# A change to a kernel

A Trainium2 kernel in Tile for eight cores. Each change is traced through the code before it is run; then its result is given, and at the end why.

## The inputs

From the reference program:

~~~python
D_MODEL = 1024
BATCH = 1
SEQ = 1024
DEPTH = 2
N_A_LAYERS = DEPTH // 2
N_B_LAYERS = DEPTH - N_A_LAYERS
GLA_HEADS = 4
GLA_DK = D_MODEL // 2
GLA_DV = D_MODEL
GLA_HK = GLA_DK // GLA_HEADS
GLA_HV = GLA_DV // GLA_HEADS
GLA_GATE_RANK = 16
GLA_GATE_NORM = 16.0
GLA_CHUNK = 64
DIFF_HEADS = 8
DIFF_HD = D_MODEL // (2 * DIFF_HEADS)
DIFF_VD = 2 * DIFF_HD
DIFF_QK = DIFF_HEADS * 2 * DIFF_HD
DIFF_V = DIFF_HEADS * DIFF_VD
Q_BLOCK = 128
ROPE_THETA = 10000.0
D_FF = 2816
CONV_WIDTH = 3
EPS = 1e-6
kernel_name = 'yoco_gla_diffattn_convffn'
_drawn_inputs = setup_float32
def setup_float32(seed: int = 0) -> dict:
    key = jax.random.key(0)
    ks = jax.random.split(key, 24)
    def nrm(k, shape, scale):
        return jax.random.normal(k, shape, jnp.float32) * scale
    def gain(k, shape):
        return 1.0 + 0.02 * jax.random.normal(k, shape, jnp.float32)
    D = D_MODEL
    return {
        'x': nrm(ks[0], (BATCH, SEQ, D), 1.0),
        'attn_norm_w': gain(ks[1], (DEPTH, D)),
        'ffn_norm_w': gain(ks[2], (DEPTH, D)),
        'gla_w_qkvg': nrm(ks[3], (N_A_LAYERS, D, 2 * GLA_DK + 2 * GLA_DV), D ** -0.5),
        'gla_w_gk1': nrm(ks[4], (N_A_LAYERS, D, GLA_GATE_RANK), D ** -0.5),
        'gla_w_gk2': nrm(ks[5], (N_A_LAYERS, GLA_GATE_RANK, GLA_DK), GLA_GATE_RANK ** -0.5),
        'gla_b_gk': nrm(ks[6], (N_A_LAYERS, GLA_DK), 0.1),
        'gla_onorm_w': gain(ks[7], (N_A_LAYERS, GLA_HV)),
        'gla_w_o': nrm(ks[8], (N_A_LAYERS, GLA_DV, D), GLA_DV ** -0.5),
        'kv_norm_w': gain(ks[9], (D,)),
        'w_kv': nrm(ks[10], (D, DIFF_QK + DIFF_V), D ** -0.5),
        'diff_w_q': nrm(ks[11], (N_B_LAYERS, D, DIFF_QK), D ** -0.5),
        'diff_lambda': nrm(ks[12], (N_B_LAYERS, 4, DIFF_HD), 0.1),
        'diff_subln_w': gain(ks[13], (N_B_LAYERS, DIFF_VD)),
        'diff_w_o': nrm(ks[14], (N_B_LAYERS, DIFF_V, D), DIFF_V ** -0.5),
        'ffn_w_in': nrm(ks[15], (DEPTH, D, 2 * D_FF), D ** -0.5),
        'ffn_conv_w': nrm(ks[16], (DEPTH, CONV_WIDTH, 2 * D_FF), CONV_WIDTH ** -0.5),
        'ffn_conv_b': nrm(ks[17], (DEPTH, 2 * D_FF), 0.02),
        'ffn_w_out': nrm(ks[18], (DEPTH, D_FF, D), D_FF ** -0.5),
        'final_norm_w': gain(ks[19], (D,)),
    }
def setup_float32(seed=0):
    import zlib
    import numpy as np
    out = dict(_drawn_inputs(seed))
    spreads = {}
    factors = {'ffn_norm_w': 2.716,
     'gla_onorm_w': 3.798,
     'kv_norm_w': 3.954,
     'diff_subln_w': 5.78,
     'final_norm_w': 2.83}
    for name, (base, spread) in spreads.items():
        noise = np.random.default_rng([zlib.crc32(name.encode()), seed]).standard_normal(out[name].shape)
        drawn = base * np.exp(spread * noise) if base else spread * noise
        out[name] = __import__('jax').numpy.asarray(drawn.astype(out[name].dtype))
    for name, factor in factors.items():
        out[name] = (out[name] * factor).astype(out[name].dtype)
    return out
def setup_inputs():
    return {k: jnp.asarray(v).astype(jnp.bfloat16) for k, v in setup_float32(0).items()}
~~~

## The kernel

This version passes the check below.

~~~python
import math
from contextlib import ExitStack
import ml_dtypes
import numpy as np
import concourse.bass as bass
from concourse import mybir
from concourse.libnrt import PhysicalAddress, get_dma_mask_from_physical, logical_to_physical_core_id
BF = mybir.dt.bfloat16
F32 = mybir.dt.float32
FR = mybir.dt.float32r
HF = mybir.dt.float16
ACTF = mybir.ActivationFunctionType
ALU = mybir.AluOpType
AX = mybir.AxisListType
G8 = [list(range(8))]
S = 1024
FF = 2816
FC = 352
TM = (128, 128, 96)
EPS = 1e-6
LAM_INIT = 0.8 - 0.6 * math.exp(-0.3 * 1)
NEG = -1e30
PIECES = ((0, 1), (1, 2), (2, 4), (4, 8))
def input_shard_spec():
    return {
        "x": (None, ("core_a", "core_b", "hbm"), None),
        "gla_w_gk2": (None, None, ("core_a", "core_b")),
        "gla_b_gk": (None, ("core_a", "core_b")),
        "gla_onorm_w": (None, "hbm"),
        "diff_w_q": (None, None, ("core_a", "core_b", "hbm")),
    }
def _consts():
    bf = ml_dtypes.bfloat16
    ident = np.eye(128, dtype=np.float32)
    negones = -np.ones((128, 128), np.float32)
    q = np.arange(128)
    mask_qk = np.where(q[None, :] > q[:, None], NEG, 0.0)
    mask_kq = mask_qk.T.copy()
    perm = np.zeros((128, 128), np.float32)
    for m in range(128):
        if m % 64 < 32:
            perm[m + 32, m] = -1.0
        else:
            perm[m - 32, m] = 1.0
    gmask = (q[:, None] <= q[None, :]).astype(np.float32)
    cm = np.concatenate([ident, negones, mask_qk, mask_kq, perm, gmask], axis=1).astype(bf)
    pos = np.arange(S, dtype=np.float32)
    inv = (10000.0 ** (-np.arange(0, 64, 2, dtype=np.float32) / 64)).astype(np.float32)
    f = pos[:, None] * inv[None, :]
    emb = np.concatenate([f, f, f, f], axis=-1)
    rope = np.concatenate([np.cos(emb).T, np.sin(emb).T], axis=1).astype(np.float32)
    return np.ascontiguousarray(cm), np.ascontiguousarray(rope)
def kernel(tc, ins, outs):
    nc = tc.nc
    with nc.allow_low_precision(reason="bf16 activations"), ExitStack() as es:
        with tc.manual_schedule(engines={mybir.EngineType.PE}):
            _body(tc, nc, ins, outs[0], es)
def _body(tc, nc, ins, out, es):
    pid = nc.sync.partition_id()
    cm_np, rope_np = _consts()
    cm_d = nc.inline_tensor(cm_np, name="cm_const")
    rope_d = nc.inline_tensor(rope_np, name="rope_const")
    V, A, P, T = nc.vector, nc.scalar, nc.gpsimd, nc.tensor
    A.preload_act_table_set("softplus")
    wp = es.enter_context(tc.tile_pool(name="wp", bufs=1))
    act = es.enter_context(tc.tile_pool(name="act", bufs=1))
    def after(dma, ins_):
        tc.add_manual_dep(dma.ins, ins_.ins.name,
                          mybir.DependencyInfo(mybir.DependencyClass.Sync, mybir.DependencyReason.DATA),
                          reason="pace load")
    def kview(ap):
        return ap.rearrange("(k p) n -> p k n", p=128)
    x_own = wp.tile([128, 1024], BF, name="x_own")
    nc.sync.dma_start(out=x_own[:], in_=ins["x"][0])
    cm = wp.tile([128, cm_np.shape[1]], BF, name="cm")
    nattn = wp.tile([128, 1024], BF, name="nattn")
    A.dma_start(out=nattn[:], in_=ins["attn_norm_w"][0:1, :].to_broadcast([128, 1024]))
    A.dma_start(out=cm[:, 0:128], in_=cm_d[:, 0:128])
    ident = cm[:, 0:128]
    negones = cm[:, 128:256]
    mask_qk = cm[:, 256:384]
    mask_kq = cm[:, 384:512]
    perm = cm[:, 512:640]
    gmask = cm[:, 640:768]
    wq_d = kview(ins["gla_w_qkvg"][0])
    hoff = (pid >> 1) * 128
    wvg = wp.tile([128, 8, 144], BF, name="wvg")
    wraw = wp.tile([128, 3, 8, 128], BF, name="wraw", tag="wqkv")
    nc.sync.dma_start(out=wvg[:, :, 128:144], in_=kview(ins["gla_w_gk1"][0]))
    nc.sync.dma_start(out=wvg[:, :, 0:128], in_=wq_d[:, :, bass.ds(pid * 128 + 1024, 128)])
    rows = wp.tile([19, 128], BF, name="rows")
    wgk2 = wp.tile([16, 128], BF, name="wgk2")
    nc.sync.dma_start(out=rows[8:9, :], in_=ins["gla_b_gk"][:, :])
    nc.sync.dma_start(out=rows[9:10, :], in_=ins["gla_onorm_w"][:, :])
    nc.sync.dma_start(out=rows[10:11, :], in_=ins["diff_subln_w"][:, :])
    nc.sync.dma_start(out=rows[0:8, :], in_=ins["attn_norm_w"][1:2, :].rearrange("l (k p) -> (l k) p", p=128))
    nc.sync.dma_start(out=rows[11:19, :], in_=ins["kv_norm_w"][:].rearrange("(k p) -> k p", p=128))
    nc.sync.dma_start(out=wgk2[:], in_=ins["gla_w_gk2"][0])
    def load_wo(src, dep=None):
        t = wp.tile([128, 8, 1024], BF, name="wo", tag="wo", bufs=1)
        v = kview(src)
        for j in range(4):
            d = nc.sync.dma_start(out=t[:, 2 * j:2 * j + 2], in_=v[:, 2 * j:2 * j + 2])
            if dep is not None:
                after(d, dep)
        return t
    def load_win(l, dep=None):
        t = wp.tile([128, 8, 2 * FC], BF, name="win", tag="win", bufs=1)
        v = kview(ins["ffn_w_in"][l])
        for j in range(2):
            for half in (1, 0):
                d = nc.sync.dma_start(out=t[:, 4 * j:4 * j + 4, half * FC:(half + 1) * FC],
                                      in_=v[:, 4 * j:4 * j + 4, bass.ds(pid * FC + half * FF, FC)])
                if dep is not None:
                    after(d, dep)
        return t
    def load_wout(l, deps=(None, None, None)):
        t = wp.tile([128, 3, 8, 1024], BF, name="wout", tag="wout", bufs=1)
        v = ins["ffn_w_out"][l].rearrange("(r q) n -> q r n", q=FC)
        def piece(j, dep=None):
            m = TM[j]
            for r in range(4):
                d = nc.sync.dma_start(out=t[0:m, j, 2 * r:2 * r + 2], in_=v[j * 128:j * 128 + m, 2 * r:2 * r + 2])
                if dep is not None:
                    after(d, dep)
        return t, piece
    crow = wp.tile([8, 2, FC], BF, name="crow")
    nrows = wp.tile([128, 2, 1024], BF, name="nrows")
    def gla_loads(dep):
        after(nc.sync.dma_start(out=wraw[:, 1], in_=wq_d[:, :, bass.ds(hoff + 512, 128)]), dep)
        after(nc.sync.dma_start(out=wraw[:, 0], in_=wq_d[:, :, bass.ds(hoff, 128)]), dep)
        after(nc.sync.dma_start(out=wraw[:, 2], in_=wq_d[:, :, bass.ds(pid * 128 + 2048, 128)]), dep)
        after(nc.sync.dma_start(out=cm[:, 128:], in_=cm_d[:, 128:]), dep)
        wo = load_wo(ins["gla_w_o"][0], dep)
        for half in range(2):
            c0 = pid * FC + half * FF
            after(nc.sync.dma_start(out=crow[0:6, half, :],
                                    in_=ins["ffn_conv_w"][:, :, bass.ds(c0, FC)].rearrange("l j c -> (l j) c")), dep)
            after(nc.sync.dma_start(out=crow[6:8, half, :], in_=ins["ffn_conv_b"][:, bass.ds(c0, FC)]), dep)
        after(nc.sync.dma_start(out=nrows[:], in_=ins["ffn_norm_w"][:, :].unsqueeze(0).to_broadcast([128, 2, 1024])), dep)
        return wo, load_win(0, dep)
    wz = wp.tile([128, 512], BF, name="wz")
    V.memset(wz[:], 0.0)
    def warm(ps_ap, n, rhs=None):
        for _ in range(n):
            T.matmul(ps_ap, wz[:, 0:128], wz[:] if rhs is None else rhs, start=True, stop=True)
    def small(name, w=1, dt=F32):
        return act.tile([128, w], dt, name=name, tag="small%d" % w, bufs=8 if w < 16 else 1)
    def f4(name, shape=(128, 1024), dt=F32):
        return act.tile(list(shape), dt, name=name, tag="f4", bufs=7)
    def b2(name, shape=(128, 1024)):
        return act.tile(list(shape), BF, name=name, tag="b2", bufs=7)
    mhalf = wp.tile([128, 8], F32, name="mhalf")
    P.memset(mhalf[:], -0.5)
    epsc = wp.tile([128, 8], F32, name="epsc")
    P.memset(epsc[:], EPS)
    identr = wp.tile([128, 128], FR, name="identr")
    ones_col = wp.tile([128, 1], BF, name="ones_col")
    V.memset(ones_col[:], 1.0)
    mark = {}
    def halves(h):
        return [x[:] for x in h] if isinstance(h, list) else [h[:, 0:512], h[:, 512:1024]]
    def rstd_halves(h, dummy=None, mid=(2, 4), then=None):
        ss = small("ss", 2)
        for half in range(2):
            junk = b2("junk")
            A.activation(junk[:, 0:512], halves(h)[half], ACTF.Square, scale=1.0 / 32,
                         accum_out=ss[:, half:half + 1])
            if half == 0:
                V.tensor_scalar(ss[:, 0:1], ss[:, 0:1], EPS, None, ALU.add)
            if dummy is not None:
                warm(dummy, mid[half], junk[:, 0:512])
        if then is not None:
            then()
        r = small("r")
        P.tensor_add(r[:], ss[:, 0:1], ss[:, 1:2])
        P.tensor_tensor(r[:], r[:], mhalf[:, 0:1], ALU.pow)
        return r
    def residual(hp):
        h = act.tile([128, 1024], FR, name="h", tag="h", bufs=2)
        for half in range(2):
            A.copy(h[:, half * 512:half * 512 + 512], hp[half][:])
        return h
    def norm_allgather(h, w, dummy, pX, tail=3, pre=2, mid=(2, 2), pieces=PIECES):
        hw = f4("hw", dt=FR)
        rd = act.tile([128, 128], FR, name="rd", bufs=1)
        mine = act.tile([128, 8, 128], HF, name="mine", tag="b2", bufs=7)
        every = act.tile([128, 8, 8, 128], HF, name="every", tag="big", bufs=2)
        def weighted(half):
            hs = slice(half * 512, half * 512 + 512)
            if w is None:
                V.tensor_copy(hw[:, hs], halves(h)[half])
            else:
                V.tensor_mul(hw[:, hs], halves(h)[half], w[:, hs])
        if pre:
            warm(dummy, pre)
        with tc.manual_schedule(engines={mybir.EngineType.DVE}):
            weighted(0)
            r = rstd_halves(h, dummy, mid, lambda: weighted(1))
            V.tensor_scalar(rd[:], ident, r[:], None, ALU.mult)
        with tc.collective(replica_groups=G8, shared_outs=[every[:]], sems=len(pieces)) as cc:
            tps = []
            for n, (a, b) in enumerate(pieces):
                again = n == 2 and pieces is PIECES
                tp = tps[0] if again else pX("tp", (128, 4, 128))
                tps.append(tp)
                o = 2 if again else 0
                for k in range(a, b):
                    T.matmul(tp[:, k - a + o, :], hw[:, k * 128:(k + 1) * 128], rd[:], start=True, stop=True)
                js = slice(a, b)
                mark["mine"] = (V.tensor_copy if n % 2 == 0 else A.copy)(mine[:, js], tp[:, o:o + b - a, :])
                inc = cc.remote_dma_broadcast_einops(every[:, :, js, :], mine[:, js, :], remote_sem=cc.sems[n],
                                                     repeat="R p k t -> S p R k t")
                cc.wait_inc(cc.sems[n], inc, acquire=[every[:, :, js, :]])
        if tail:
            warm(dummy, tail)
        return every
    def mm_group(tiles, every, halves_last=False):
        first = None
        for j, (a, b) in enumerate(PIECES):
            pairs = [(x, half) for x in tiles for half in range(2)]
            if j == len(PIECES) - 1 and halves_last:
                pairs = [(x, half) for half in range(2) for x in tiles]
            for (psum, w, m), half in pairs:
                for k in range(a, b):
                    i = T.matmul(psum[0:m, half * 512:(half + 1) * 512], w[:, k, :],
                                 every[:, half * 4:(half + 1) * 4, k, :], start=(k == 0), stop=(k == 7))
                    if j == len(PIECES) - 1 and first is None:
                        first = i
        return first
    ps_es = ExitStack()
    ps = ps_es.enter_context(tc.tile_pool(name="ps0", bufs=1, space=bass.MemoryType.PSUM))
    def pA(name, shape=(128, 512), dt=F32):
        return ps.tile(list(shape), dt, name=name, tag="A", bufs=8)
    pB = pA
    vec = wp.tile([128, 19], F32, name="vec")
    cvec = wp.tile([128, 2, 3, 8], F32, name="cvec")
    nbgk = wp.tile([128, 1], F32, name="nbgk")
    def hsl(half):
        return slice(half * 512, half * 512 + 512)
    vt = act.tile([128, 8, 144], BF, name="vt")
    rmask = f4("rmask")
    dec = act.tile([128, 16], F32, name="dec")
    dk = act.tile([128, 8, 2], F32, name="dk")
    stb = act.tile([128, 8, 128], BF, name="stb")
    pay = act.tile([128, 8, 65], F32, name="pay", tag="hT0", bufs=1)
    payb = pay[:].bitcast(BF)
    bd = b2("bd", (128, 8, 128))
    with tc.manual_schedule(engines={mybir.EngineType.DVE, mybir.EngineType.Activation, mybir.EngineType.Pool}):
        kp = [pA("kp") for _ in range(2)]
        qp = [pA("qp") for _ in range(2)]
        warm(kp[0][:], 8)
        P.memset(rmask[:], 1.0)
        P.memset(rmask[:].rearrange("p (n c) -> p n c", c=64)[:, :, 0:1], 0.0)
        pieces0 = ((0, 2), (2, 4), (4, 6), (6, 8))
        every = norm_allgather(x_own, nattn, kp[0][:], pA, tail=0, pre=0, mid=(2, 2), pieces=pieces0)
        wo0, win0 = gla_loads(mark["mine"])
        vpb = pA("vpb", (128, 19), BF)
        T.transpose(vpb[:], rows[:], ident[0:19, 0:19])
        V.tensor_copy(vec[:], vpb[:])
        V.tensor_scalar(nbgk[:], vec[:, 8:9], -1.0, None, ALU.mult)
        V.tensor_copy(identr[:], ident)
        warm(kp[0][:], 6)
        t1 = b2("t1")
        k_in = b2("k_in")
        k_end = b2("k_end")
        q_in = b2("q_in")
        q_in2 = b2("q_in2")
        sp = f4("sp")
        bcum = f4("bcum")
        eb = f4("eb")
        enb = f4("enb")
        st = act.tile([128, 8, 128], F32, name="st", tag="big", bufs=2)
        vps = [pA("vps", (128, 3, 144)) for _ in range(3)]
        def v_mm(i, a, b):
            for k in range(a, b):
                m = T.matmul(vps[i // 3][:, i % 3, :], every[:, i, k, :], wvg[:, k, :],
                             start=(k == 0 and i % 3 == 0), stop=(k == 7 and (i % 3 == 2 or i == 7)),
                             skip_group_check=True)
            return m
        def proj(psum, c, half, a, b):
            for k in range(a, b):
                T.matmul(psum[half][:], wraw[:, c, k, :], every[:, half * 4:(half + 1) * 4, k, :],
                         start=(k == 0), stop=(k == 7))
        def vcopy(eng, g, lo, hi):
            n = 3 if g < 2 else 2
            (eng.copy if eng is A else eng.tensor_copy)(vt[:, 3 * g:3 * g + n, lo:hi], vps[g][:, 0:n, lo:hi])
        def gate_t1(g):
            t1p = pB("t1p", (128, 512), BF)
            for i in range(4):
                T.transpose(t1p[0:16, i * 128:(i + 1) * 128], vt[:, 4 * g + i, 128:144], ident)
            V.tensor_copy(t1[0:16, hsl(g)], t1p[0:16, :])
        def gate_z(g):
            z = pB("z", (128, 512))
            T.matmul(z[:], wgk2[:], t1[0:16, hsl(g)], start=True, stop=True)
            A.activation(sp[:, hsl(g)], z[:], ACTF.Softplus, scale=-1.0, bias=nbgk[:])
        def scan(g):
            V.tensor_tensor_scan(bcum[:, hsl(g)], rmask[:, hsl(g)], sp[:, hsl(g)], 0.0, ALU.mult, ALU.add)
        for a, b in pieces0[:-1]:
            for i in range(8):
                v_mm(i, a, b)
        a, b = pieces0[-1]
        for i in range(8):
            v_mm(i, a, b)
            if i in (2, 5, 7):
                vcopy(V, i // 3, 128, 144)
                vcopy(A, i // 3, 0, 128)
        proj(kp, 1, 0, 0, 2)
        gate_t1(0)
        gate_t1(1)
        proj(kp, 1, 0, 2, 5)
        gate_z(0)
        gate_z(1)
        scan(0)
        scan(1)
        proj(kp, 1, 0, 5, 8)
        proj(kp, 1, 1, 0, 8)
        proj(qp, 0, 0, 0, 8)
        proj(qp, 0, 1, 0, 8)
        bl = bcum[:].rearrange("p (n c) -> p n c", c=64)[:, :, 63]
        A.activation(dec[:], bl, ACTF.Exp, scale=-1.0 / 16)
        A.activation(dk[:, :, 1], dec[:].rearrange("p (i o) -> p i o", o=2)[:, :, 1], ACTF.Copy)
        d2 = dec[:].rearrange("p (i o) -> p i o", o=2)
        V.tensor_mul(dk[:, :, 0], d2[:, :, 0], d2[:, :, 1])
        for half in range(2):
            A.activation(enb[:, hsl(half)], bcum[:, hsl(half)], ACTF.Exp, scale=1.0 / 16)
            A.activation(eb[:, hsl(half)], bcum[:, hsl(half)], ACTF.Exp, scale=-1.0 / 16)
        def kend(half, eng):
            hs = hsl(half)
            eng.tensor_mul(k_end[:, hs].rearrange("p (n c) -> p n c", c=64),
                         k_in[:, hs].rearrange("p (n c) -> p n c", c=64),
                         dk[:, 4 * half:4 * half + 4, :].rearrange("p i o -> p (i o)").unsqueeze(2).to_broadcast([128, 8, 64]))
        def qpart(half, part=None):
            hs = hsl(half)
            def v4(ap):
                return ap[:, hs].rearrange("p (i o c) -> p i o c", o=2, c=64)
            for o in range(2):
                if part not in (None, o):
                    continue
                V.scalar_tensor_tensor(v4(q_in2 if o == 0 else q_in)[:, :, o, :],
                                       qp[half][:].rearrange("p (i o c) -> p i o c", o=2, c=64)[:, :, o, :], 128.0 ** -0.5,
                                       v4(eb)[:, :, o, :], ALU.mult, ALU.mult)
            if part in (None, 2):
                P.tensor_mul(v4(q_in2)[:, :, 1, :], v4(q_in)[:, :, 1, :],
                         dec[:, 8 * half:8 * half + 8].rearrange("p (i o) -> p i o", o=2)[:, :, 0:1]
                         .to_broadcast([128, 4, 64]))
        def ke_xpose(half):
            tp = pB("ketp", (128, 4, 128), BF)
            for j in range(4):
                i = 4 * half + j
                T.transpose(tp[:, j, :], k_end[:, i * 128:(i + 1) * 128], ident)
            A.copy(keT[:, 4 * half:4 * half + 4], tp[:])
        def scores(half):
            sps = pB("sps", (128, 4, 128))
            for j in range(4):
                t0 = (4 * half + j) * 128
                T.matmul(sps[0:64, j, :], k_in[:, t0:t0 + 64], q_in2[:, t0:t0 + 128], start=True, stop=True)
                T.matmul(sps[64:128, j, 0:64], k_in[:, t0 + 64:t0 + 128], q_in2[:, t0:t0 + 64], start=True, stop=True)
                T.matmul(sps[64:128, j, 64:128], k_in[:, t0 + 64:t0 + 128], q_in[:, t0 + 64:t0 + 128], start=True, stop=True)
            return sps
        def mask(half, sps):
            bs = slice(4 * half, 4 * half + 4)
            V.tensor_mul(bd[:, bs, :], sps[:], gmask.unsqueeze(1).to_broadcast([128, 4, 128]))
        def contrib(half):
            cps = pB("cps", (128, 4, 128))
            for j in range(4):
                i = 4 * half + j
                if i < 7:
                    T.matmul(cps[:, j, :], keT[:, i, :], vt[:, i, 0:128], start=True, stop=True)
            return cps
        def state(half, j, cps):
            i = 4 * half + j
            if i == 0:
                V.tensor_copy(st[:, 1, :], cps[:, 0, :])
            else:
                V.scalar_tensor_tensor(st[:, i + 1, :], st[:, i, :], dk[:, i, 0:1], cps[:, j, :], ALU.mult, ALU.add)
            A.copy(stb[:, i + 1, :], st[:, i + 1, :])
        def gates_out(half):
            A.activation(gr[:, hsl(half)], gp[half][:], ACTF.Silu)
        def out_half(half, dummy):
            op = pA("op")
            for j in range(4):
                i = 4 * half + j
                T.matmul(op[:, j * 128:(j + 1) * 128], vt[:, i, 0:128], bd[:, i, :], start=True, stop=(i == 0))
                if i > 0:
                    T.matmul(op[:, j * 128:(j + 1) * 128], stb[:, i, :], q_in2[:, i * 128:(i + 1) * 128],
                             start=False, stop=True)
            hs = hsl(half)
            A.activation(sq[:, hs], op[:], ACTF.Square)
            V.scalar_tensor_tensor(payb[:, 4 * half:4 * half + 4, 0:128], op[:].rearrange("p (s t) -> p s t", t=128),
                                   vec[:, 9:10], gr[:, hs].rearrange("p (s t) -> p s t", t=128), ALU.mult, ALU.mult)
            return dummy
        def out_ss(half, dummy):
            ssp = pB("ssp", (128, 4))
            warm(dummy[:], 2)
            for j in range(4):
                i = 4 * half + j
                T.matmul(ssp[:, j:j + 1], sq[:, i * 128:(i + 1) * 128], ones_col[:], start=True, stop=True)
            V.tensor_copy(pay[:, 4 * half:4 * half + 4, 64:65], ssp[:].unsqueeze(2))
        for half in range(2):
            V.tensor_mul(k_in[:, hsl(half)], kp[half][:], enb[:, hsl(half)])
            kend(half, V if half == 0 else P)
        gr = f4("gr")
        sq = b2("sq")
        keT = b2("keT", (128, 8, 128))
        gp = [pA("gp"), pA("gp")]
        def g_mm(half, ks):
            for k in ks:
                T.matmul(gp[half][:], wraw[:, 2, k, :], every[:, half * 4:(half + 1) * 4, k, :],
                         start=(k == 0), stop=(k == 7))
        g_mm(0, range(8))
        ke_xpose(0)
        g_mm(1, range(0, 4))
        c0 = contrib(0)
        qpart(0)
        ke_xpose(1)
        s0 = scores(0)
        g_mm(1, range(4, 8))
        gates_out(0)
        state(0, 0, c0)
        qpart(1, 0)
        state(0, 1, c0)
        qpart(1, 1)
        state(0, 2, c0)
        qpart(1, 2)
        state(0, 3, c0)
        c1 = contrib(1)
        s1 = scores(1)
        state(1, 0, c1)
        mask(0, s0)
        state(1, 1, c1)
        mask(1, s1)
        state(1, 2, c1)
        gates_out(1)
        wps0 = pA("wps")
        out_half(0, wps0)
        warm(wps0[:], 2)
        out_half(1, wps0)
        out_ss(0, wps0)
        out_ss(1, wps0)
        warm(wps0[:], 7)
    wout0, wout0_piece = load_wout(0)
    ps_es.close()
    ps_es = ExitStack()
    ps = ps_es.enter_context(tc.tile_pool(name="ps0b", bufs=1, space=bass.MemoryType.PSUM, reuse_waits="tile"))
    def pA(name, shape=(128, 512), dt=F32):
        return ps.tile(list(shape), dt, name=name, tag="A", bufs=8)
    ys = [pA("y") for _ in range(6)]
    h1p = [pA("h1p") for _ in range(2)]
    warm(ys[0][:], 4)
    rx = act.tile([128, 8, 65], F32, name="rx", tag="hx0", bufs=1)
    with tc.collective(replica_groups=G8, shared_outs=[rx[:]], sems=1) as cc:
        inc = cc.remote_dma_broadcast_einops(rx[:], pay[:], remote_sem=cc.sems[0], rearrange="R p S f -> S p R f")
        cc.wait_inc(cc.sems[0], inc, acquire=[rx[:]])
    cvp = h1p[0][:].bitcast(BF)[:, 0:48].rearrange("p (a b c) -> p a b c", a=2, b=3)
    for half in range(2):
        for t in range(3):
            T.transpose(cvp[0:TM[t], half, t, :], crow[:, half, t * 128:t * 128 + TM[t]], ident[0:8, 0:8])
    V.tensor_copy(cvec[:, :, 0:2], cvp[:, :, 0:2])
    V.tensor_copy(cvec[0:96, :, 2], cvp[0:96, :, 2])
    rxb = rx[:].bitcast(BF)
    s4 = small("s4", 4)
    dgs = f4("dgs", (128, 4, 128), FR)
    ysb = act.tile([128, 4, 1024], FR, name="ysb", tag="big", bufs=2)
    ssr = rx[:, :, 64].rearrange("p (h o) -> p h o", o=2)
    with tc.manual_schedule(engines={mybir.EngineType.DVE, mybir.EngineType.Activation}):
        V.tensor_add(s4[:], ssr[:, :, 0], ssr[:, :, 1])
        V.tensor_scalar(s4[:], s4[:], 1.0 / 256, EPS, ALU.mult, ALU.add)
        P.tensor_tensor(s4[:], s4[:], mhalf[:, 0:4], ALU.pow)
        for h in range(4):
            for half in range(2):
                n = 2 * h + half
                if n >= 6:
                    ys.append(pA("y"))
                hs = slice(half * 512, half * 512 + 512)
                for kk in range(2):
                    i = T.matmul(ys[n][:], rxb[:, 2 * h + kk, 0:128], wo0[:, 2 * h + kk, hs], start=(kk == 0),
                                 stop=(kk == 1))
                    if n == 0 and kk == 0:
                        wout0_piece(0, i)
                (V.tensor_copy if half else A.copy)(ysb[:, h, hs], ys[n][:])
            if h == 1:
                V.tensor_mul(dgs[:], ident.unsqueeze(1).to_broadcast([128, 4, 128]),
                             s4[:].unsqueeze(2).to_broadcast([128, 4, 128]))
        for half in range(2):
            hs = slice(half * 512, half * 512 + 512)
            T.matmul(h1p[half][:], ident, x_own[:, hs], start=True, stop=False)
        for h in range(4):
            for half in range(2):
                hs = slice(half * 512, half * 512 + 512)
                T.matmul(h1p[half][:], dgs[:, h, :], ysb[:, h, hs], start=False, stop=(h == 3))
    ps_es.close()
    ps_es = ExitStack()
    ps = ps_es.enter_context(tc.tile_pool(name="ps0c", bufs=1, space=bass.MemoryType.PSUM, reuse_waits="tile"))
    def pA(name, shape=(128, 1024), dt=F32):
        return ps.tile(list(shape), dt, name=name, tag="A", bufs=4)
    def ffn(l, h, win, load_out, mid=None):
        first = pA("up")
        every = norm_allgather(h, nrows[:, l], first[:, 0:512], pA)
        h = residual(h)
        hT = [act.tile([128, 8, 128], BF, name="hT%d" % t, tag="hT%d" % t, bufs=1) for t in range(3)]
        P.memset(hT[2][TM[2]:128], 0.0)
        hx = [act.tile([128, 8, 128], BF, name="hx%d" % t, tag="hx%d" % t, bufs=1) for t in range(3)]
        ups = {}
        def up(half, t):
            ups[half, t] = first if (half, t) == (1, 0) else pA("up")
            c0 = half * FC + t * 128
            return ups[half, t], win[:, :, c0:c0 + TM[t]], TM[t]
        def cv(half, kind, t):
            return cvec[0:TM[t], half, t, (6 + l if kind == 3 else 3 * l + kind):(6 + l if kind == 3 else 3 * l + kind) + 1]
        gs = {}
        def conv(half, t, n=1):
            u = ups[half, t]
            m = TM[t]
            c = f4("c")
            if half == 1:
                gs[t] = f4("g")
            w = 1024 // n
            for b in range(n):
                lo, hi = b * w, (b + 1) * w
                A.activation(c[0:m, lo:hi], u[0:m, lo:hi], ACTF.Identity, bias=cv(half, 3, t), scale=cv(half, 2, t))
                for d in (1, 2):
                    l0 = max(lo, d)
                    V.scalar_tensor_tensor(c[0:m, l0:hi], u[0:m, l0 - d:hi - d], cv(half, 2 - d, t), c[0:m, l0:hi],
                                           ALU.mult, ALU.add)
                if half == 1:
                    A.activation(gs[t][0:m, lo:hi], c[0:m, lo:hi], ACTF.Silu)
                else:
                    V.tensor_mul(hT[t][0:m].rearrange("p a b -> p (a b)")[:, lo:hi], c[0:m, lo:hi], gs[t][0:m, lo:hi])
        def send(t):
            with tc.collective(replica_groups=G8, shared_outs=[hx[t][:]], sems=1) as cc:
                inc = cc.remote_dma_broadcast_einops(hx[t][:], hT[t][:], remote_sem=cc.sems[0],
                                                     rearrange="R p S f -> S p R f")
                cc.wait_inc(cc.sems[0], inc, acquire=[hx[t][:]])
        got = mm_group([up(1, 0), up(0, 0), up(1, 1)], every)
        wout = load_out(got)
        conv(1, 0)
        conv(0, 0)
        send(0)
        conv(1, 1)
        mm_group([up(0, 1)], every)
        conv(0, 1)
        send(1)
        mm_group([up(1, 2)], every)
        conv(1, 2)
        mm_group([up(0, 2)], every)
        conv(0, 2, n=2)
        send(2)
        yp = [pA("yp", (128, 512)) for _ in range(2)]
        warm(yp[0][:], 3)
        for half in range(2):
            T.matmul(yp[half][:], identr[:], h[:, half * 512:half * 512 + 512], start=True, stop=False)
        def out_mm(t, r, half):
            hs = slice(half * 512, half * 512 + 512)
            return T.matmul(yp[half][:], hx[t][0:TM[t], r, :], wout[0:TM[t], t, r, hs], start=False,
                            stop=(t == 2 and r == 7))
        for t in range(2):
            for r in range(8):
                for half in range(2):
                    out_mm(t, r, half)
        for half in range(2):
            hs = slice(half * 512, half * 512 + 512)
            for r in range(8):
                i = out_mm(2, r, half)
                if mid is not None and r == 0 and half == 0:
                    mid(i)
        return yp
    wkvq = wp.tile([128, 3, 8, 128], BF, name="wkvq", tag="wqkv")
    rope = []
    lamp = wp.tile([128, 4, 64], BF, name="lamp")
    def ffn0_loads(dep):
        wout0_piece(1, dep)
        wout0_piece(2, dep)
        wkv_d = kview(ins["w_kv"])
        after(nc.sync.dma_start(out=wkvq[:, 0], in_=wkv_d[:, :, bass.ds(pid * 128, 128)]), dep)
        after(nc.sync.dma_start(out=wkvq[:, 1], in_=wkv_d[:, :, bass.ds(pid * 128 + 1024, 128)]), dep)
        after(nc.sync.dma_start(out=wkvq[:, 2], in_=kview(ins["diff_w_q"][0])), dep)
        after(nc.sync.dma_start(out=lamp[:], in_=ins["diff_lambda"][0].unsqueeze(0).to_broadcast([128, 4, 64])), dep)
        return wout0
    def rope_loads(dep):
        for a in range(2):
            rope.append(f4("rope"))
            after(nc.sync.dma_start(out=rope[a][:], in_=rope_d[:, a * 1024:(a + 1) * 1024]), dep)
    h2 = ffn(0, h1p, win0, ffn0_loads, rope_loads)
    for k in range(8):
        P.tensor_scalar(wkvq[:, 0, k], wkvq[:, 0, k], vec[:, 11 + k:12 + k], 1.0, ALU.mult, ALU.mult)
        P.tensor_scalar(wkvq[:, 1, k], wkvq[:, 1, k], vec[:, 11 + k:12 + k], 1.0, ALU.mult, ALU.mult)
        P.tensor_scalar(wkvq[:, 2, k], wkvq[:, 2, k], vec[:, k:k + 1], 1.0, ALU.mult, ALU.mult)
    ps_es.close()
    ps_es = ExitStack()
    ps = ps_es.enter_context(tc.tile_pool(name="psq", bufs=1, space=bass.MemoryType.PSUM, reuse_waits="tile"))
    def pB(name, shape=(128, 512), dt=F32):
        return ps.tile(list(shape), dt, name=name, tag="B", bufs=4)
    first_b = pB("first_b")
    warm(first_b[:], 1)
    kps = [ps.tile([128, 512], F32, name="kps", tag="A", bufs=4) for _ in range(2)]
    qps = [ps.tile([128, 512], F32, name="qps", tag="A", bufs=4) for _ in range(2)]
    every = norm_allgather(h2, None, kps[0][:], pB)
    h2 = residual(h2)
    got = None
    raws, t1s = {}, {}
    def raw(p, scale, half):
        raws[half, scale] = b2("raw")
        A.activation(raws[half, scale][:, 0:512], p[half][:], ACTF.Copy, scale=scale)
    def qk_mm(p, c, half, a, b):
        for k in range(a, b):
            i = T.matmul(p[half][:], wkvq[:, c, k, :], every[:, half * 4:(half + 1) * 4, k, :],
                         start=(k == 0), stop=(k == 7))
        return i
    def rot_mm(scale, half, rot):
        T.matmul(rot[:], perm, raws[half, scale][:, 0:512], start=True, stop=True)
        return rot
    for j, (a, b) in enumerate(PIECES[:-1]):
        for half in range(2):
            qk_mm(kps, 0, half, a, b)
            qk_mm(qps, 2, half, a, b)
    a, b = PIECES[-1]
    got = qk_mm(kps, 0, 0, a, b)
    qk_mm(qps, 2, 0, a, b)
    raw(kps, 1.0, 0)
    raw(qps, 0.125, 0)
    qk_mm(kps, 0, 1, a, b)
    rots0 = [rot_mm(1.0, 0, pB("rot")), None]
    qk_mm(qps, 2, 1, a, b)
    rots0[1] = rot_mm(0.125, 0, pB("rot"))
    wo1 = load_wo(ins["diff_w_o"][0], got)
    win1 = load_win(1, got)
    wout1, wout1_piece = load_wout(1)
    for j in range(3):
        wout1_piece(j, got)
    fnw = wp.tile([128, 1024], BF, name="fnw")
    after(nc.sync.dma_start(out=fnw[:], in_=ins["final_norm_w"][:].unsqueeze(0).to_broadcast([128, 1024])), got)
    lprod = small("lprod", 128)
    V.tensor_mul(lprod[:].rearrange("p (a b) -> p a b", a=2), lamp[:, 0::2, :], lamp[:, 1::2, :])
    lsum = small("lsum", 2)
    V.tensor_reduce(lsum[:], lprod[:].rearrange("p (a b) -> p a b", a=2), AX.X, ALU.add)
    lexp = small("lexp", 2)
    A.activation(lexp[:], lsum[:], ACTF.Exp)
    nlam = wp.tile([128, 1], F32, name="nlam")
    V.tensor_sub(nlam[:], lexp[:, 1:2], lexp[:, 0:1])
    V.tensor_scalar(nlam[:], nlam[:], -LAM_INIT, None, ALU.add)
    subw = wp.tile([128, 1], F32, name="subw")
    V.tensor_scalar(subw[:], vec[:, 10:11], 1.0 - LAM_INIT, None, ALU.mult)
    kT = act.tile([128, 1024], BF, name="kT", tag="hT0", bufs=1)
    qT = act.tile([128, 1024], BF, name="qT", tag="hT2", bufs=1)
    vext = act.tile([128, 8, 129], BF, name="vext", tag="hx2", bufs=1)
    pay2 = act.tile([128, 8, 128], BF, name="pay2", tag="hT1", bufs=1)
    order = [1, 0, 2, 3, 4, 5, 6, 7]
    hand = {mybir.EngineType.DVE, mybir.EngineType.Activation, mybir.EngineType.Pool}
    vt4 = [None, None]
    def rope_a(p, scale, half):
        hs = slice(half * 512, half * 512 + 512)
        t1s[half, scale] = f4("rt1")
        V.scalar_tensor_tensor(t1s[half, scale][:, 0:512], p, scale, rope[0][:, hs], ALU.mult, ALU.mult)
    def rope_b(scale, half, rot):
        hs = slice(half * 512, half * 512 + 512)
        V.tensor_mul(t1s[half, scale][:, 512:1024], rot[:], rope[1][:, hs])
    def rope_c(scale, half, dst, eng):
        hs = slice(half * 512, half * 512 + 512)
        t = t1s[half, scale]
        eng.tensor_add(dst[:, hs], t[:, 0:512], t[:, 512:1024])
    def vproj(i, pool=None):
        g = i // 4
        if i % 4 == 0:
            vt4[g] = pB("vps") if pool is None else pool.tile([128, 512], F32, name="vps", tag="O", bufs=2)
        for k in range(8):
            T.matmul(vt4[g][:, (i % 4) * 128:(i % 4) * 128 + 128], every[:, i, k, :], wkvq[:, 1, k, :],
                     start=(k == 0), stop=(k == 7))
        if i % 4 == 3:
            A.copy(vext[:, 4 * g:4 * g + 4, 0:128], vt4[g][:].rearrange("p (a b) -> p a b", a=4))
    mxs, Os, ocs, rs = {}, {}, {}, {}
    def units(qb):
        nk = qb + 1
        return [(0, min(4, nk))] + ([(4, nk)] if nk > 4 else [])
    def s_mask(qb):
        tiles = [psx.tile([128, 2, 512], F32, name="s_ps", tag="ST", bufs=3) for _ in units(qb)]
        b0, b1 = units(qb)[-1]
        w = (b1 - b0) * 128
        for c in range(2):
            T.matmul(tiles[-1][:, c, w - 128:w], ident, mask_qk, start=True, stop=False, skip_group_check=True)
        return tiles
    def s_pairs(qb, tiles):
        qs = slice(qb * 128, qb * 128 + 128)
        for (b0, b1), t in zip(units(qb), tiles):
            w = (b1 - b0) * 128
            for c in range(2):
                cp = slice(64 * c, 64 * c + 64)
                T.matmul(t[:, c, 0:w], qT[cp, qs], kT[cp, b0 * 128:b1 * 128], start=(b1 != qb + 1), stop=True,
                         skip_group_check=True)
    def s_max(qb, tiles):
        un = units(qb)
        mx = small("mx", 4)
        for ci, ((b0, b1), t) in enumerate(zip(un, tiles)):
            V.tensor_reduce(mx[:, 2 * ci:2 * ci + 2], t[:, :, 0:(b1 - b0) * 128], AX.X, ALU.max)
        if len(un) == 2:
            V.tensor_max(mx[:, 0:2], mx[:, 0:2], mx[:, 2:4])
        dg = act.tile([128, 2, 128], BF, name="dg", bufs=3)
        (P if qb >= 3 else V).tensor_mul(dg[:], ident.unsqueeze(1).to_broadcast([128, 2, 128]),
                                         mx[:, 0:2].unsqueeze(2).to_broadcast([128, 2, 128]))
        mxs[qb] = dg
    def t_max(qb, b0, b1):
        w = b1 - b0
        dg = mxs[qb]
        t_ps = psx.tile([128, 2, 4, 128], F32, name="t_ps", tag="ST", bufs=3)
        for c in range(2):
            T.matmul(t_ps[:, c, 0:w, :], negones, dg[:, c].unsqueeze(1).to_broadcast([128, w, 128]),
                     start=True, stop=False)
        if b1 == qb + 1:
            for c in range(2):
                T.matmul(t_ps[:, c, w - 1, :], ident, mask_kq, start=False, stop=False)
        return t_ps
    def t_pairs(qb, b0, b1, t_ps):
        qs = slice(qb * 128, qb * 128 + 128)
        for kb in range(b0, b1):
            ks = slice(kb * 128, kb * 128 + 128)
            for c in range(2):
                cp = slice(64 * c, 64 * c + 64)
                T.matmul(t_ps[:, c, kb - b0, :], kT[cp, ks], qT[cp, qs], start=False, stop=(kb == b1 - 1))
    def t_exp(b0, b1, t_ps):
        pT = act.tile([128, 2, 4, 128], BF, name="pT", tag="b2", bufs=7)
        A.activation(pT[:, :, 0:b1 - b0, :], t_ps[:, :, 0:b1 - b0, :], ACTF.Exp)
        return pT
    def do_AV(qb, b0, b1, pT):
        if b0 == 0:
            Os[qb] = psx.tile([128, 2, 129], F32, name="o_ps", tag="O", bufs=2)
        o_ps = Os[qb]
        last = b1 == qb + 1
        for c in range(2):
            for kb in range(b0, b1):
                T.matmul(o_ps[:, c, :], pT[:, c, kb - b0, :], vext[:, kb, :],
                         start=(kb == 0 and c == 0), stop=(last and c == 1 and kb == b1 - 1),
                         skip_group_check=True)
        if last:
            rho = small("rho", 2)
            V.reciprocal(rho[:, 0:1], o_ps[:, 1, 128:129])
            V.scalar_tensor_tensor(rho[:, 0:1], o_ps[:, 0, 128:129], nlam[:], rho[:, 0:1], ALU.mult, ALU.mult)
            oc = act.tile([128, 128], F32, name="oc", bufs=4)
            V.tensor_copy(oc[:], o_ps[:, 0, 0:128])
            V.scalar_tensor_tensor(oc[:], o_ps[:, 1, 0:128], rho[:, 0:1], oc[:], ALU.mult, ALU.add)
            V.tensor_scalar(rho[:, 1:2], o_ps[:, 0, 128:129], EPS ** 0.5, None, ALU.mult)
            ocs[qb] = (oc, rho)
    def fin_b(qb):
        oc, rho = ocs[qb]
        jk = act.tile([128, 128], BF, name="jk", bufs=2)
        r = small("ra")
        if qb == order[7]:
            V.scalar_tensor_tensor(jk[:], oc[:], 1.0 / 128, oc[:], ALU.mult, ALU.mult, accum_out=r[:])
        else:
            A.activation(jk[:], oc[:], ACTF.Square, scale=128.0 ** -0.5, accum_out=r[:])
        V.scalar_tensor_tensor(r[:], rho[:, 1:2], rho[:, 1:2], r[:], ALU.mult, ALU.add)
        P.tensor_tensor(r[:], r[:], mhalf[:, 0:1], ALU.pow)
        rs[qb] = r
    def fin_c(qb):
        on = act.tile([128, 128], BF, name="on", bufs=4)
        A.activation(on[:], ocs[qb][0][:], ACTF.Copy, scale=rs[qb][:])
        ocs[qb] = on
    def fin_d(qb):
        onT = psx.tile([128, 128], BF, name="onT", tag="O", bufs=2)
        T.transpose(onT[:], ocs[qb][:], ident)
        A.activation(pay2[:, qb, :], onT[:], ACTF.Copy, scale=subw[:])
    with tc.manual_schedule(engines=hand):
        V.memset(vext[:, :, 128:129], 1.0)
        rope_a(kps[0][:], 1.0, 0)
        rope_a(qps[0][:], 0.125, 0)
        rope_b(1.0, 0, rots0[0])
        rope_b(0.125, 0, rots0[1])
        rope_c(1.0, 0, kT, P)
        rope_c(0.125, 0, qT, V)
        raw1 = f4("raw1")
        A.copy(raw1[:, 0:512], kps[1][:])
        A.activation(raw1[:, 512:1024], qps[1][:], ACTF.Copy, scale=0.125)
        for i in range(4):
            vproj(i)
        ps_es.close()
        ps_es = ExitStack()
        psx = ps_es.enter_context(tc.tile_pool(name="ps1", bufs=1, space=bass.MemoryType.PSUM, reuse_waits="tile"))
        raw1b = b2("raw1b")
        A.copy(raw1b[:], raw1[:])
        for qb in order[:2]:
            tiles = s_mask(qb)
            s_pairs(qb, tiles)
            s_max(qb, tiles)
        t1s[1, 1.0], t1s[1, 0.125] = f4("rt1"), f4("rt1")
        P.tensor_mul(t1s[1, 1.0][:, 0:512], raw1[:, 0:512], rope[0][:, 512:1024])
        P.tensor_mul(t1s[1, 0.125][:, 0:512], raw1[:, 512:1024], rope[0][:, 512:1024])
        pend, fin = None, []
        def second_half():
            for n, (scale, dst) in enumerate(((1.0, kT), (0.125, qT))):
                rot = psx.tile([128, 512], F32, name="rot1", tag="O", bufs=2)
                T.matmul(rot[:], perm, raw1b[:, n * 512:(n + 1) * 512], start=True, stop=True)
                rope_b(scale, 1, rot)
                rope_c(scale, 1, dst, P if n == 0 else V)
        second_half()
        for n, qb in enumerate(order):
            if n == 2:
                for i in range(4, 8):
                    vproj(i, psx)
            un = units(qb)
            for u, (b0, b1) in enumerate(un):
                t_ps = t_max(qb, b0, b1)
                ahead = order[n + 2] if u == len(un) - 1 and n + 2 < 8 else None
                if ahead is not None:
                    tiles = s_mask(ahead)
                t_pairs(qb, b0, b1, t_ps)
                if ahead is not None:
                    s_pairs(ahead, tiles)
                pT = t_exp(b0, b1, t_ps)
                if u == 0 and n >= 3:
                    fin_d(order[n - 3])
                if pend is not None:
                    do_AV(*pend)
                if ahead is not None:
                    s_max(ahead, tiles)
                pend = (qb, b0, b1, pT)
            if n >= 1:
                fin_b(order[n - 1])
            if n >= 2:
                fin_c(order[n - 2])
        do_AV(*pend)
        dm = psx.tile([128, 2, 512], F32, name="dm", tag="ST", bufs=3)
        fin_d(order[5])
        fin_c(order[6])
        fin_b(order[7])
        fin_d(order[6])
        warm(dm[:, 0], 5)
        fin_c(order[7])
        fin_d(order[7])
    ps_es.close()
    ps_es = ExitStack()
    ps = ps_es.enter_context(tc.tile_pool(name="ps2", bufs=1, space=bass.MemoryType.PSUM, reuse_waits="tile"))
    dummy = [ps.tile([128, 512], F32, name="dummy", tag="A", bufs=8) for _ in range(6)][0]
    h3 = [ps.tile([128, 512], F32, name="h3", tag="A", bufs=8) for _ in range(2)]
    rx2 = act.tile([128, 8, 128], BF, name="rx2", tag="hx1", bufs=1)
    with tc.collective(replica_groups=G8, shared_outs=[rx2[:]], sems=1) as cc:
        inc = cc.remote_dma_broadcast_einops(rx2[:], pay2[:], remote_sem=cc.sems[0], rearrange="R p S f -> S p R f")
        cc.wait_inc(cc.sems[0], inc, acquire=[rx2[:]])
    warm(dummy[:], 6)
    for half in range(2):
        T.matmul(h3[half][:], identr[:], h2[:, half * 512:half * 512 + 512], start=True, stop=False)
    for half in range(2):
        hs = slice(half * 512, half * 512 + 512)
        for k in range(8):
            T.matmul(h3[half][:], rx2[:, k, :], wo1[:, k, hs], start=False, stop=(k == 7))
    ps_es.close()
    ps_es = ExitStack()
    ps = ps_es.enter_context(tc.tile_pool(name="ps3", bufs=1, space=bass.MemoryType.PSUM, reuse_waits="tile"))
    def pA(name, shape=(128, 1024), dt=F32):
        return ps.tile(list(shape), dt, name=name, tag="A", bufs=4)
    h4 = ffn(1, h3, win1, lambda dep: wout1)
    r = rstd_halves(h4)
    fin = b2("fin")
    fe = act.tile([128, 8, 1024], BF, name="fe", tag="big", bufs=2)
    ov = out[0].rearrange("(r p) f -> p r f", p=128)
    cols = [slice(j * 256, j * 256 + 256) for j in range(4)]
    for js in cols:
        V.scalar_tensor_tensor(fin[:, js], h4[js.start // 512][:, js.start % 512:js.start % 512 + 256], r[:], fnw[:, js], ALU.mult, ALU.mult)
    with tc.collective(replica_groups=G8, shared_outs=[fe[:]], sems=4) as cc:
        for arm in tc.SwitchCoreId([mybir.EngineType.Pool, mybir.EngineType.SP], n=512):
            rank = arm.logical % 8
            phys = [logical_to_physical_core_id(arm.logical - rank + c, arm.node_id_4, trn_type="TRN2") for c in range(8)]
            to = PhysicalAddress.from_phys(phys[0])
            masks = [get_dma_mask_from_physical(p, phys[0]) for p in phys]
            for js, sem in zip(cols, cc.sems):
                cc.remote_dma(fe[:, rank, js], fin[:, js], remote_sem=sem, pid=to.pnc, routing_id=to.rid,
                              dma_engine_mask=masks[rank])
            if rank == 0:
                for js, sem in zip(cols, cc.sems):
                    cc.wait_inc(sem, sum(m.bit_count() for m in masks), acquire=[fe[:, :, js]])
                    nc.sync.dma_start(out=ov[:, :, js], in_=fe[:, :, js])
    ps_es.close()
~~~

## The check

Each version is built for the chip and then run in the instruction-level simulator with its race detector on. The run must end, and the outputs must be finite and agree with the reference within bounds. A version can fail by a data race, a semaphore race, a deadlock, NaN or inf, wrong values, a read of memory that it has not written, or a refusal by the build. The simulator fills memory that was never written with NaN and refuses most reads of bytes that still belong to an earlier tile. Tile gives a tile its slot at its first write; tiles of one tag take their slots in the order in which the code first writes them, while other ready work may be reordered; a deadlock over slots is found when the kernel is built.

## Change 1, to the kernel above

~~~diff
--- before.py
+++ after.py
@@ -672,26 +672,36 @@
     def units(qb):
         nk = qb + 1
         return [(0, min(4, nk))] + ([(4, nk)] if nk > 4 else [])
+    def st_tiles(w, name):
+        if w <= 2:
+            t = psx.tile([128, 2, w, 128], F32, name=name, tag="ST", bufs=6)
+            return [t], [t[:, 0], t[:, 1]]
+        ts = [psx.tile([128, w, 128], F32, name=name, tag="ST", bufs=6) for _ in range(2)]
+        return ts, [t[:] for t in ts]
     def s_mask(qb):
-        tiles = [psx.tile([128, 2, 512], F32, name="s_ps", tag="ST", bufs=3) for _ in units(qb)]
-        b0, b1 = units(qb)[-1]
-        w = (b1 - b0) * 128
+        tiles = [st_tiles(b1 - b0, "s_ps") for b0, b1 in units(qb)]
+        ts, view = tiles[-1]
+        w = units(qb)[-1][1] - units(qb)[-1][0]
         for c in range(2):
-            T.matmul(tiles[-1][:, c, w - 128:w], ident, mask_qk, start=True, stop=False, skip_group_check=True)
+            T.matmul(view[c][:, w - 1, :], ident, mask_qk, start=(c == 0 or len(ts) == 2), stop=False,
+                     skip_group_check=True)
         return tiles
     def s_pairs(qb, tiles):
         qs = slice(qb * 128, qb * 128 + 128)
-        for (b0, b1), t in zip(units(qb), tiles):
-            w = (b1 - b0) * 128
+        for (b0, b1), (ts, view) in zip(units(qb), tiles):
             for c in range(2):
                 cp = slice(64 * c, 64 * c + 64)
-                T.matmul(t[:, c, 0:w], qT[cp, qs], kT[cp, b0 * 128:b1 * 128], start=(b1 != qb + 1), stop=True,
+                T.matmul(view[c], qT[cp, qs], kT[cp, b0 * 128:b1 * 128], start=(b1 != qb + 1), stop=True,
                          skip_group_check=True)
     def s_max(qb, tiles):
         un = units(qb)
         mx = small("mx", 4)
-        for ci, ((b0, b1), t) in enumerate(zip(un, tiles)):
-            V.tensor_reduce(mx[:, 2 * ci:2 * ci + 2], t[:, :, 0:(b1 - b0) * 128], AX.X, ALU.max)
+        for ci, (ts, view) in enumerate(tiles):
+            if len(ts) == 1:
+                V.tensor_reduce(mx[:, 2 * ci:2 * ci + 2], ts[0][:].rearrange("p c a b -> p c (a b)"), AX.X, ALU.max)
+            else:
+                for c in range(2):
+                    V.tensor_reduce(mx[:, 2 * ci + c:2 * ci + c + 1], ts[c][:].rearrange("p a b -> p (a b)"), AX.X, ALU.max)
         if len(un) == 2:
             V.tensor_max(mx[:, 0:2], mx[:, 0:2], mx[:, 2:4])
         dg = act.tile([128, 2, 128], BF, name="dg", bufs=3)
@@ -701,24 +711,35 @@
     def t_max(qb, b0, b1):
         w = b1 - b0
         dg = mxs[qb]
-        t_ps = psx.tile([128, 2, 4, 128], F32, name="t_ps", tag="ST", bufs=3)
-        for c in range(2):
-            T.matmul(t_ps[:, c, 0:w, :], negones, dg[:, c].unsqueeze(1).to_broadcast([128, w, 128]),
-                     start=True, stop=False)
+        ts, view = st_tiles(w, "t_ps")
+        if len(ts) == 1:
+            T.matmul(ts[0][:], negones, dg[:].unsqueeze(2).to_broadcast([128, 2, w, 128]), start=True, stop=False,
+                     skip_group_check=True)
+        else:
+            for c in range(2):
+                T.matmul(view[c], negones, dg[:, c].unsqueeze(1).to_broadcast([128, w, 128]), start=True, stop=False,
+                         skip_group_check=True)
         if b1 == qb + 1:
             for c in range(2):
-                T.matmul(t_ps[:, c, w - 1, :], ident, mask_kq, start=False, stop=False)
-        return t_ps
+                T.matmul(view[c][:, w - 1, :], ident, mask_kq, start=False, stop=False, skip_group_check=True)
+        return ts, view
     def t_pairs(qb, b0, b1, t_ps):
         qs = slice(qb * 128, qb * 128 + 128)
         for kb in range(b0, b1):
             ks = slice(kb * 128, kb * 128 + 128)
             for c in range(2):
                 cp = slice(64 * c, 64 * c + 64)
-                T.matmul(t_ps[:, c, kb - b0, :], kT[cp, ks], qT[cp, qs], start=False, stop=(kb == b1 - 1))
+                T.matmul(t_ps[1][c][:, kb - b0, :], kT[cp, ks], qT[cp, qs], start=False, stop=(kb == b1 - 1),
+                         skip_group_check=True)
     def t_exp(b0, b1, t_ps):
         pT = act.tile([128, 2, 4, 128], BF, name="pT", tag="b2", bufs=7)
-        A.activation(pT[:, :, 0:b1 - b0, :], t_ps[:, :, 0:b1 - b0, :], ACTF.Exp)
+        ts, view = t_ps
+        w = b1 - b0
+        if len(ts) == 1:
+            A.activation(pT[:, :, 0:w, :], ts[0][:], ACTF.Exp)
+        else:
+            for c in range(2):
+                A.activation(pT[:, c, 0:w, :], ts[c][:], ACTF.Exp)
         return pT
     def do_AV(qb, b0, b1, pT):
         if b0 == 0:
@@ -817,12 +838,12 @@
             if n >= 2:
                 fin_c(order[n - 2])
         do_AV(*pend)
-        dm = psx.tile([128, 2, 512], F32, name="dm", tag="ST", bufs=3)
+        dm = psx.tile([128, 512], F32, name="dm", tag="ST", bufs=6)
         fin_d(order[5])
         fin_c(order[6])
         fin_b(order[7])
         fin_d(order[6])
-        warm(dm[:, 0], 5)
+        warm(dm[:], 5)
         fin_c(order[7])
         fin_d(order[7])
     ps_es.close()
~~~

### Trace

1. The diff, hunk by hunk.
 - New `st_tiles(w, name)`: for `w <= 2` one PSUM tile `[128, 2, w, 128]` holding both heads (c = 0, 1); otherwise two tiles `[128, w, 128]`. Tag "ST" goes from `bufs=3` to `bufs=6`.
 - `s_mask`: takes tiles from `st_tiles`; `start` becomes `(c == 0 or len(ts) == 2)`.
 - `s_pairs`: output is `view[c]`, 3-D.
 - `s_max`: one reduce for a shared tile, two reduces into single columns of `mx` otherwise.
 - `t_max`: one wide `negones` matmul for a shared tile, two otherwise; group checks are skipped.
 - `t_pairs`, `t_exp`: index through `view` / `ts`; `t_exp` issues one or two activations.
 - `dm`: `[128, 512]`, tag "ST", `bufs=6`.

2. PSUM space. The largest "ST" tile is now 2·2·128·4 = 2048 bytes (w = 2) or 4·128·4 = 2048 bytes (w = 4), one bank. Six "ST" slots plus `tag="O", bufs=2` make 8 banks. The old layout was 3·2 + 2 = 8. It fits exactly, and no tile crosses a bank.

3. Can six slots deadlock? The peak is one `t_max` unit plus the scores for `ahead`. At n = 3, qb = 3: t takes 2 (w = 4); ahead = 5 has units (0,4) and (4,6), 2 + 1. Total 5. At n = 4, qb = 4: the last unit has w = 1, 1 slot; ahead = 6 takes 2 + 2. Total 5. At n = 5, qb = 5: t takes 1, ahead = 7 takes 4. Total 5.
 Earlier tiles are released by `t_exp` or `s_max`. Each of those depends on matmuls already issued before the requesting one: `do_AV(*pend)` precedes `s_max(ahead, tiles)` in the code and follows `s_pairs`, and its slots are tag "O". No cycle is found.

4. First-write order. `s_mask` writes only the last unit; the first unit of a two-unit block is written in `s_pairs`, so its slots are taken there. Both precede the release in `s_max`, and the total in step 3 already counts them all.

5. Accumulation bits in a shared score tile, qb = 1, w = 2. `s_mask` c = 0 has start True: the bank's bits clear, columns 128..255 are written and their bits set. c = 1 has start False: columns 384..511 have clear bits, so they are overwritten and set. Does the second mask add stale data? No; the Trainium skill's PSUM page says a matmul without `first_mm` overwrites where the bit is clear.
 `s_pairs` has `start=(b1 != qb + 1)`, False here. c = 0 covers columns 0..255: 0..127 overwrite, 128..255 add the mask. c = 1 does likewise over 256..511. Had c = 1 used start True, head 0's mask bits would have been cleared; the new condition avoids that. A non-last unit is always (0,4), so start True there meets only private tiles.

6. Bits in `t_max`. Shared: one matmul with start True over 2·w·128 ≤ 512 columns sets every bit; the masks and `t_pairs` all add. Private: each tile has its own start True in its own bank. The values are right provided the writes land one after another.

7. Shapes. The rhs `dg[:].unsqueeze(2).to_broadcast([128, 2, w, 128])` has three free dims, steps 128, 0, 1, and matches `ts[0][:]`. For `s_pairs` the out is `[128, w, 128]` and the rhs `[64, w*128]`; counts are equal, and `mm_group` already mixes a flat output with a 3-D rhs. `s_max` reads `"p c a b -> p c (a b)"`, contiguous, two results into two columns; the private branch fills columns 2ci and 2ci+1, so `V.tensor_max` reads four written columns. `t_exp` writes the same part of `pT` as before. Every element read was written: no NaN from padding.

8. Which array rows do the matmuls use? In `s_pairs`, `cp = slice(64 * c, 64 * c + 64)` and the operands are `qT[cp, qs]`, `kT[cp, ...]`. Head 0 contracts over partitions 0..63, row tile 0; head 1 over 64..127, row tile 64. The skill's TensorE page says the row tile follows from where the operands start in SBUF, and that matmuls in distinct row groups run concurrently, starting about 4 ns apart. Question: do the two now write one bank at once?
 Before: `[128, 2, 512]` F32 has 2048 bytes per c, so each head, and so each row tile, had its own bank. `t_ps [128, 2, 4, 128]` was the same.
 After, w = 2: `t[:, 0]` is bytes 0..1023 and `t[:, 1]` bytes 1024..2047 of one bank, over all 128 partitions, so all four quadrants coincide. For w = 1 they are bytes 0..511 and 512..1023 of the same bank.

9. First trip: `order[0]` is 1, so `units(1)` = [(0, 2)], w = 2, shared. `s_pairs` issues c = 0 (rows 0..63, 256 columns), then at once c = 1 (rows 64..127, 256 columns) into the same bank. No instruction or semaphore stands between them; both are on the TensorE queue. Does queue order protect them? The skill's PSUM page says different row tiles may not access one bank at the same time, that software must synchronise them, and that two such writes into one bank × quadrant were measured to raise a collision at 4 or more fp32 columns per matmul. Disjoint columns do not help. Tile gives two TensorE instructions queue order only and excepts exactly this case. Nothing closes the suspicion.

10. Does it recur? `t_pairs` at qb = 1 alternates c = 0, c = 1 for kb = 0, 1 into one shared bank: row tiles 0, 64, 0, 64. qb = 0, qb = 4 (w = 1) and qb = 5 (unit (4,6)) do the same in both passes. qb = 2, 3, 6 and 7 use private tiles and are free of it. The mask and `negones` matmuls contract over all 128 rows, so they are not a pair of row tiles of one mode.

11. Does any other matmul of the kernel already do this? `scores` writes `sps[0:64...]` and `sps[64:128...]` with K = 128: column tiles, disjoint partitions, allowed. `out_mm` uses rows 0..127 or 0..95, all starting at row 0. The attention pairs are the only operands starting at partition 64, and they had private banks until this change.

12. `dm` is a one-bank tile written only by `warm`, with six slots free to rotate; nothing there.

13. Weighing. Slots, accumulation flags, shapes and coverage hold. The fault is the bank shared by two row tiles, met at the first `s_pairs` (qb = 1) and on every schedule, since the PE order is fixed by hand. It is a PSUM bank conflict between unordered TensorE writes, so the forecast is a data race. The remaining doubt is whether the simulator's detector counts row tiles; if it did not, the values would come out right.

Verdict before the run: it fails with a data race (chance of passing: 22 in 100).

### Result

The version failed with a data race.

~~~text
concourse.bass_interp.WorkerRaceCondition: Worker process crashed during simulation: 1 (exit code 1), 2 (exit code 1), 3 (exit code 1), 4 (exit code 1), 5 (exit code 1), 6 (exit code 1), 7 (exit code 1), 8 (exit code 1)
Worker 1 raised bass_rust.PsumBankConflict: PSUM bank conflict (core 0): PE WRITE(s_ps_1124) and the earlier PE WRITE(s_ps_1124) both use PSUM bank 0, partitions 0-31, and nothing orders them: the earlier instruction is PE instruction #992 and engine PE is only synchronized with PE instructions through #922. PSUM collision: two Tensor Engine matmuls from different row tiles (stationary operands at SBUF partitions 0 and 64, tiling mode 64x128) write the same PSUM bank quadrant (partitions 0-127 and 0-127) without ordering. The PE array runs different row tiles of one tiling mode concurrently; o [cut]
Prior Instruction I-1127 :  PE Matmult wait:S[Pool_88]>=40 out=[dt.float32@s_ps_1124_set:[[512, 128], [1, 256]]] in=[dt.bfloat16@kT_1066_set:[[1024, 64], [1, 256]], dt.bfloat16@qT_1067_set+128:[[1024, 64], [1, 128]]] start_tensor_calc=False stop_tensor_calc=True tile_size=(64, 128) tile_position=(0, 0) ldweights=False  layer=timed_kernel
Current Instruction I-1128 :  PE Matmult out=[dt.float32@s_ps_1124_set+256:[[512, 128], [1, 256]]] in=[dt.bfloat16@kT_1066_set+65536:[[1024, 64], [1, 256]], dt.bfloat16@qT_1067_set+65664:[[1024, 64], [1, 128]]] start_tensor_calc=False stop_tensor_calc=True tile_size=(64, 128) tile_position=(64, 0) ldweights=False  update:S[PE_88]+=4 layer=timed_kernel
Prior Instruction Traceback:
File "kernel.py", line 57, in kernel
_body(tc, nc, ins, outs[0], es)
File "kernel.py", line 802, in _body
s_pairs(qb, tiles)
File "kernel.py", line 694, in s_pairs
T.matmul(view[c], qT[cp, qs], kT[cp, b0 * 128:b1 * 128], start=(b1 != 
~~~

## Trying a fix

Step 9 found it: the message's I-1127 and I-1128, PE writes to `s_ps_1124` in bank 0 from row tiles 0 and 64, are the two heads of `s_pairs` at qb = 1. Removing the shared branch of `st_tiles` also mends step 10's recurrences.

~~~diff
--- before.py
+++ after.py
@@ -674,7 +674,4 @@
         return [(0, min(4, nk))] + ([(4, nk)] if nk > 4 else [])
     def st_tiles(w, name):
-        if w <= 2:
-            t = psx.tile([128, 2, w, 128], F32, name=name, tag="ST", bufs=6)
-            return [t], [t[:, 0], t[:, 1]]
         ts = [psx.tile([128, w, 128], F32, name=name, tag="ST", bufs=6) for _ in range(2)]
         return ts, [t[:] for t in ts]
~~~

Every head gets its own bank for all widths, in both score passes, so row tiles 0 and 64 never meet in one. The new risk is the slot count: two for the current `t_max`, plus four for a two-unit `ahead`, is exactly six. That matches the old three double tiles, and earlier releases precede each reuse in code order. Each head starts its own accumulation. A fault hidden in the private branch is the small remaining risk. Chance of passing: 91 in 100.

The patched version passed the check.

The run confirms that per-head tiles with six slots build and pass; the patched version was not run on a chip. The patch cures the fault. It gives up the narrow blocks' shared tile and the spare slot, leaves the `len(ts) == 1` branches unused, and keeps one-bank tiles per head. Semaphore waits between the heads' matmuls in `s_pairs` and `t_pairs` would be another place to mend; no run tested them.

## Why change 1 failed

The deciding rule, in the message and on the Trainium skill's PSUM page, is that software must order writes from different row tiles of one tiling mode into one bank quadrant. Before the change, `[128, 2, 512]` and `[128, 2, 4, 128]` in F32 gave each head its own bank. A chip would be harmed: that page reports a collision error measured for two such writes at four or more fp32 columns.

The trace in hindsight. The forecast was right, and step 9 decided it. Step 13's doubt, whether the detector counts row tiles, is settled: it does. The recurrences listed in step 10 were not reached by the failing run, and the patched version gives them private banks too.

Step 3's sums stand when recounted: each total is 5 of the six slots. In the patched version the `t_max` unit and a two-unit block ahead take 2 + 2 + 2, all six, and it was built without a deadlock.

To carry over. When a change packs outputs of matmuls whose operands start at different SBUF partitions (here 0 and 64, contraction 64) into one PSUM tile, check that row tiles of one tiling mode do not write the same bank quadrant unordered, even at disjoint columns.
